# A change to a kernel

A Trainium2 kernel in raw Bass. Each change is traced through the code before it is run; then its result is given, and at the end why.

## The inputs

From the reference program:

~~~python
D_MODEL = 2048
BATCH = 1
SEQ = 256
DEPTH = 2
CHUNK = 64
N_MIXERS = 3
NORM_EPS = 1e-6
NEG = -1e30
D_FF = -(-8 * D_MODEL // (3 * 256)) * 256
CONV_WIDTH = 31
MLA_HEADS = D_MODEL // 128
Q_LORA_RANK = 512
KV_LORA_RANK = 512
QK_NOPE_DIM = 128
QK_ROPE_DIM = 64
V_HEAD_DIM = 128
MLA_ROPE_THETA = 10000.0
Q_BLOCK = 128
SWA_HEAD_DIM = 64
SWA_HEADS = D_MODEL // SWA_HEAD_DIM
SWA_KV_HEADS = SWA_HEADS // 8
WINDOW = 128
WINDOW_CHUNKS = WINDOW // CHUNK
SWA_ROPE_THETA = 150000.0
N_CONV_LAYERS = len(range(0, DEPTH, N_MIXERS))
N_MLA_LAYERS = len(range(1, DEPTH, N_MIXERS))
N_SWA_LAYERS = len(range(2, DEPTH, N_MIXERS))
kernel_name = 'hybrid_chunk_causal_conv_mla_swa_encoder'
~~~

The reference program's inputs, by name, type and shape:

~~~text
x: float32 [1, 256, 2048]
positions: int32 [1, 256]
attn_norm_g: float32 [2, 2048]
ffn_norm_g: float32 [2, 2048]
final_norm_g: float32 [2048]
conv_w_pw1: float32 [1, 2048, 4096]
conv_b_pw1: float32 [1, 4096]
conv_w_dw: float32 [1, 31, 2048]
conv_b_dw: float32 [1, 2048]
conv_ln_g: float32 [1, 2048]
conv_ln_b: float32 [1, 2048]
conv_w_pw2: float32 [1, 2048, 2048]
conv_b_pw2: float32 [1, 2048]
mla_w_dq: float32 [1, 2048, 512]
mla_q_norm_g: float32 [1, 512]
mla_w_uq: float32 [1, 512, 3072]
mla_w_dkv: float32 [1, 2048, 576]
mla_kv_norm_g: float32 [1, 512]
mla_w_ukv: float32 [1, 512, 4096]
mla_w_o: float32 [1, 2048, 2048]
swa_w_qkv: float32 [0, 2048, 2560]
swa_b_qkv: float32 [0, 2560]
swa_sinks: float32 [0, 32]
swa_w_o: float32 [0, 2048, 2048]
swa_b_o: float32 [0, 2048]
ffn_w_gate: float32 [2, 2048, 5632]
ffn_w_up: float32 [2, 2048, 5632]
ffn_w_down: float32 [2, 5632, 2048]
~~~

## The kernel

This version passes the check below. Parts that the changes do not touch are left out, as marked.

~~~python
from contextlib import ExitStack
import numpy as np
import concourse.bass as bass
from concourse import mybir
from concourse.alu_op_type import AluOpType as ALU
F32 = mybir.dt.float32
F32R = mybir.dt.float32r
I32 = mybir.dt.int32
ACT = mybir.ActivationFunctionType
AX = mybir.AxisListType
P = 128
D = 2048
S = 256
TT = S // P
KT = D // P
DFF = 5632
CH = 512
GK = 4
KG = KT // GK
RING = 4
LANDED = 64
EPS = 1e-6
TAPS = 31
HALO = TAPS - 1
CC = D // CH
CM = CH // P
HALVES = 2 * CC
PE_TAPS_LAST = 14
DVE_STEPS = 2 * TAPS
HEADS = 16
NOPE = 128
ROPE = 64
VD = 128
LORA = 512
LT = LORA // P
QH = NOPE + ROPE
KVH = NOPE + VD
PAIRS = HEADS // 2
SM_SCALE = float(QH) ** -0.5
NEG = -1e30
FC = DFF // CH
G_PW1 = 0
G_PW2 = G_PW1 + 2 * CC * KG
G_FFN0 = G_PW2 + CC * KG
G_DQ = G_FFN0 + 3 * FC * KG
G_DKV = G_DQ + KG
G_KR = G_DKV + KG
G_ATT = G_KR + 1
G_WO = G_ATT + 2 * PAIRS
G_FFN1 = G_WO + CC * KG
R_ATTN, R_FFN, R_LNG, R_LNB, R_BDW, R_QN, R_KVN = 0, 32, 64, 80, 96, 112, 116
R_ALL = 120
PI_DIGITS = 314159265358979323846264338327950288419716939937510582097494
TWO_PI = 2 * PI_DIGITS / 10 ** 59
TURN_BITS = 12
TURN_PIECES = 5
# ... lines 57 to 63 left out
def encoder(nc, x, positions, attn_norm_g, ffn_norm_g, final_norm_g, conv_w_pw1, conv_b_pw1, conv_w_dw,
# ... lines 65 to 67 left out
    with ctx:
        def sb(name, shape, dt=F32):
            return ctx.enter_context(nc.sbuf_tensor(name, shape, dt))
        def sem(name):
            return ctx.enter_context(nc.semaphore(name))
        resid = sb("resid", [P, TT, D])
        ytmp = sb("ytmp", [P, TT, D])
        x_hi = sb("x_hi", [P, KT, S], F32R)
        with nc.sbuf_tensor("x_f", [P, KT, S], F32) as x_f:
            pass
        x_lo = sb("x_lo", [P, KT, S], F32R)
        raw = sb("raw", [P, RING, GK * CH])
        w_hi = sb("w_hi", [P, RING, GK * CH], F32R)
        with nc.sbuf_tensor("below_diag", [P, 2, GK * CH], F32):
            with nc.sbuf_tensor("diag_last", [P, 2, PE_TAPS_LAST, P], F32) as diag_last:
                pass
        w_lo = sb("w_lo", [P, RING, GK * CH], F32R)
        a_hi = sb("a_hi", [P, 2, LT, S], F32R)
        a_lo = sb("a_lo", [P, 2, LT, S], F32R)
        row_bc = sb("row_bc", [P, D])
        scratch = sb("scratch", [P, 3584])
        ident = sb("ident", [P, P])
        tap_col = sb("tap_col", [P, TAPS, KT])
        vec_col = sb("vec_col", [P, R_ALL])
# ... lines 92 to 107 left out
        ps = ctx.enter_context(nc.psum_tensor("ps", [P, 8, 512], F32))
# ... lines 109 to 111 left out
        ang, a_top, a_low, frac, turns, whole, pos_f, pos_i = [scratch[:, S * n:S * n + S] for n in range(8)]
        vbuf = scratch[:, 0:CM * (S + HALO)].rearrange("p (m s) -> p m s", m=CM)
        o = CM * (S + HALO)
        acc = scratch[:, o:o + CM * S].rearrange("p (m s) -> p m s", m=CM)
# ... lines 116 to 140 left out
        def hi32(ap):
            return ap.bitcast(F32)
# ... lines 143 to 146 left out
        final_g_in = sem("final_g_in")
        raw_in = [sem(f"raw_in{n}") for n in range(RING)]
        hi_done = sem("hi_done")
        lo_dve = sem("lo_dve")
        group_used = sem("group_used")
        consts = sem("consts")
        vec_t = sem("vec_t")
# ... lines 154 to 159 left out
        y_act = sem("y_act")
        y_dve = sem("y_dve")
        x_tr = sem("x_tr")
        xf_act = sem("xf_act")
        xf_dve = sem("xf_dve")
        xhi_done = sem("xhi_done")
        xlo_done = sem("xlo_done")
        glu_sig_done = sem("glu_sig_done")
        glu_done = sem("glu_done")
        conv_step = sem("conv_step")
        diag_done = sem("diag_done")
        row_done = sem("row_done")
        conv_tr = sem("conv_tr")
# ... lines 173 to 203 left out
        stored = sem("stored")
        def val(n0, i=None, per=0):
            return n0 if i is None else i * per + n0
        def wait_lo(eng, g, i=None, per=0):
            eng.wait_ge(lo_dve, val(g - G_PW2 + 1, i, per))
        def norm_counts(n):
            return KT * (n - 1)
        def small_inputs():
            def rows(v):
                return v.rearrange("(t p) -> t p", p=P)
            return [(vec_row[R_ATTN:R_ATTN + 32, :], attn_norm_g.rearrange("l (t p) -> (l t) p", p=P)),
                    (vec_row[R_FFN:R_FFN + 32, :], ffn_norm_g.rearrange("l (t p) -> (l t) p", p=P)),
                    (vec_row[R_LNG:R_LNG + KT, :], rows(conv_ln_g[0])), (vec_row[R_LNB:R_LNB + KT, :], rows(conv_ln_b[0])),
                    (vec_row[R_BDW:R_BDW + KT, :], rows(conv_b_dw[0])), (vec_row[R_QN:R_QN + LT, :], rows(mla_q_norm_g[0])),
                    (vec_row[R_KVN:R_KVN + LT, :], rows(mla_kv_norm_g[0])), (bias1_row, rows(conv_b_pw1[0])),
                    (tap_row, conv_w_dw[0].rearrange("w (t p) -> (w t) p", p=P).rearrange("(q r) p -> r q p", q=4)),
                    (freq[:, :], inv_freq)]
        block = ctx.enter_context(nc.Block())
        @block.sync
        def _(sp):
            def load(src, g, i=None, per=0, cols=CH, tiles=GK):
                slot = g % RING
                if g < G_PW2 + RING:
                    sp.wait_ge(group_used, g - RING + 1)
                else:
                    wait_lo(sp, g - RING, i, per)
                sp.dma_start(raw[:, slot, 0:tiles * cols].rearrange("p (k n) -> p k n", k=tiles),
                             src).then_inc(raw_in[slot], LANDED)
            def tile_rows(w, rows, cols):
                return w.rearrange("(k p) n -> p k n", p=P)[:, rows, cols]
            x_t = x[0].rearrange("(t p) d -> p t d", p=P)
            small = small_inputs()
            for t in range(TT):
                sp.dma_start(resid[:, t, :], x_t[:, t, :]).then_inc(x_in[t], 16)
            w1 = conv_w_pw1[0].rearrange("(k p) (h n) -> p k h n", p=P, h=2)
            def pw1_loads(s):
                for j in range(KG):
                    g = G_PW1 + KG * s + j
                    slot = g % RING
                    if g >= RING:
                        sp.wait_ge(group_used, g - RING + 1)
                    dst = raw[:, slot, :].rearrange("p (k h n) -> p k h n", k=GK, h=2)
                    for h in range(2):
                        if s == 0 and j == 1 and h == 0:
                            for n in range(len(small) // 2):
                                sp.dma_start(*small[n]).then_inc(small_in, 16)
                            sp.wait_ge(small_in, 16 * 10)
                        sp.dma_start(dst[:, :, h, :], w1[:, GK * j:GK * j + GK, h, CH // 2 * s:CH // 2 * (s + 1)]
                                     ).then_inc(raw_in[slot], LANDED // 2)
            for s in range(HALVES):
                pw1_loads(s)
            def square_loads(w, g0):
                for j in range(KG):
                    load(tile_rows(w, slice(GK * j, GK * j + GK), slice(0, CH)), g0 + j)
                with sp.Fori(0, CC - 1) as i:
                    for j in range(KG):
                        load(tile_rows(w, slice(GK * j, GK * j + GK), bass.ds(i * CH + CH, CH)), g0 + KG + j, i, KG)
            square_loads(conv_w_pw2[0], G_PW2)
            def ffn_loads(l, g0):
                wg, wu, wd = ffn_w_gate[l], ffn_w_up[l], ffn_w_down[l]
                def up(g, c, i=None, per=0):
                    base = 0 if i is None else i * CH
                    for n, w in ((0, wg), (1, wu)):
                        for j in range(KG):
                            load(tile_rows(w, slice(GK * j, GK * j + GK), bass.ds(base + CH * c, CH)),
                                 g + KG * n + j, i, per)
                def down(g, c, i=None, per=0):
                    base = 0 if i is None else i * CH
                    for n in range(CC):
                        load(wd[bass.ds(base + CH * c, CH), CH * n:CH * n + CH].rearrange("(k p) n -> p k n", p=P),
                             g + n, i, per)
                up(g0, 0)
                with sp.Fori(0, FC - 1) as i:
                    up(g0 + 2 * KG, 1, i, 3 * KG)
                    down(g0 + 4 * KG, 0, i, 3 * KG)
                down(g0 + 3 * KG * FC - KG, FC - 1)
# ... lines 280 to 310 left out
        def _(pool):
            pool.memset(ident[:, :], 0.0).then_inc(consts, 1)
            pool.wait_ge(consts, 1)
            pool.affine_select(out=ident[:, :], in_=ident[:, :], compare_op=ALU.not_equal, fill=1.0, base=0,
                               pattern=[[-1, P]], channel_multiplier=1).then_inc(consts, 1)
            pool.wait_ge(rstd_ready, RSTD[3])
            half = ROPE // 2
            eye = ident[:, :].rearrange("p (h r) -> p h r", h=2)
            swap2 = swap.rearrange("p (h r) -> p h r", h=2)
            pool.tensor_scalar(swap2[:, :, 0:half], eye[:, :, half:ROPE], -1.0, None, ALU.mult).then_inc(swaps, 1)
            pool.tensor_copy(swap2[:, :, half:ROPE], eye[:, :, 0:half]).then_inc(swaps, 1)
            pool.wait_ge(swaps, 2)
            for n in range(2):
                pool.tensor_copy(twice[:, ROPE * n:ROPE * n + ROPE], ident[0:ROPE, 0:ROPE]).then_inc(swaps, 1)
                pool.tensor_copy(swap_twice[:, ROPE * n:ROPE * n + ROPE], swap[0:ROPE, 0:ROPE]).then_inc(swaps, 1)
            pool.memset(mask, 0.0).then_inc(swaps, 1)
            pool.wait_ge(swaps, 7)
            pool.memset(mask[0:64, 64:128], NEG).then_inc(swaps, 1)
            pool.memset(mask[0:64, 320:384], NEG).then_inc(swaps, 1)
            pool.wait_ge(final_g_in, 16)
            for idx, (n, t) in enumerate(FINAL):
                pool.wait_ge(out_added, ADDED[5] + TT * CC * (FC - 1) + idx + 1)
                pool.tensor_tensor(ytmp[:, t, CH * n:CH * n + CH], resid[:, t, CH * n:CH * n + CH],
                                   row_bc[:, CH * n:CH * n + CH], ALU.mult).then_inc(scaled_g, 1)
        @block.scalar
        def _(act):
# ... lines 337 to 339 left out
            act.wait_ge(consts, 2)
            act.activation(esum[:, 0:1], ident[:, 0:1], ACT.Square).then_inc(warm, 1)
            act.wait_ge(warm, 1)
            def hi(g, i=None, per=0):
                slot = g % RING
                act.wait_ge(raw_in[slot], val(LANDED * (g // RING + 1), i, LANDED * per // RING))
                if g >= G_PW2 + RING:
                    act.wait_ge(group_used, val(g - RING + 1, i, per))
                act.activation(w_hi[:, slot, :], raw[:, slot, :], ACT.Copy).then_inc(hi_done, 1)
            def first_norm(gain):
                act.wait_ge(x_in[0], 16)
                act.activation(ytmp[:, 0, :], resid[:, 0, :], ACT.Square, accum_out=stat[:, 0:1]).then_inc(sq_act, 1)
                act.wait_ge(x_in[1], 16)
                act.activation(ytmp[:, 1, D // 2:], resid[:, 1, D // 2:], ACT.Square, accum_out=ssq[:, 1, 0:1]).then_inc(sq_act, 1)
                act.dma_start(row_bc[:, :], conv_b_pw2[0:1, :].to_broadcast([P, D])).then_inc(bias2_in, 16)
                act.wait_ge(rstd_ready, 1)
                for n in range(CC):
                    act.activation(ytmp[:, 0, CH * n:CH * n + CH], resid[:, 0, CH * n:CH * n + CH], ACT.Copy,
                                   scale=rstd[:, 0:1]).then_inc(y_act, 1)
                act.wait_ge(vec_done, 1)
                for b in range(0, KT // 2, 2):
                    act.wait_ge(x_tr, b + 1)
                    for k in (2 * b, 2 * b + 1):
                        act.activation(x_f[:, k, :], ps[:, b, S * (k % 2):S * (k % 2) + S], ACT.Copy,
                                       scale=vec_col[:, gain + k:gain + k + 1]).then_inc(xf_act, 1)
            def chunk_hi(norm, n, gain):
                for kk in range(GK):
                    k = GK * n + kk
                    if kk % 2 == 0:
                        act.wait_ge(x_tr, XT[norm] + k // 2 + 1)
                    act.activation(x_hi[:, k, :], ps[:, TBANK[norm][n] + kk // 2, S * (kk % 2):S * (kk % 2) + S],
                                   ACT.Copy, scale=vec_col[:, gain + k:gain + k + 1]).then_inc(xhi_done, 1)
            def norm(norm, gain, done=0):
                for n in range(done, CC):
                    chunk_hi(norm, n, gain)
                act.wait_ge(out_added, ADDED[norm])
                act.activation(ytmp[:, 0, :], resid[:, 0, :], ACT.Square, accum_out=stat[:, 0:1]).then_inc(sq_act, 1)
            first_norm(R_ATTN)
            act.wait_ge(vec_done, 3)
            for mm in range(2):
                for w in range(PE_TAPS_LAST):
                    act.activation(diag_last[:, mm, w, :], ident[:, :], ACT.Copy,
                                   scale=tap_col[:, w, KT - 2 + mm:KT - 1 + mm]).then_inc(diag_done, 1)
            def gate_sigmoid(s):
                u = s % 2
                act.wait_ge(group_used, G_PW1 + KG * s + KG)
                if s >= 2:
                    act.wait_ge(glu_done, 2 * (s - 1))
                for mm in range(2):
                    col = KT + 2 * s + mm
                    act.activation(glu_sig[:, 2 * u + mm, :], ps[:, 2 * u + 1, S * mm:S * mm + S], ACT.Sigmoid,
                                   bias=bias1_col[:, col:col + 1]).then_inc(glu_sig_done, 1)
            def rows_out(s):
                for t in range(TT):
                    act.wait_ge(conv_tr, TT * s + t + 1)
                    act.activation(ytmp[:, t, CH // 2 * s:CH // 2 * (s + 1)], ps[:, 4 + 2 * (s % 2) + t, 0:CH // 2],
                                   ACT.Copy).then_inc(row_done, 1)
            for s in range(HALVES - 1):
                gate_sigmoid(s)
                if s > 0:
                    rows_out(s - 1)
            hi(G_PW2)
            hi(G_PW2 + 1)
            gate_sigmoid(HALVES - 1)
            rows_out(HALVES - 2)
            hi(G_PW2 + 2)
            hi(G_PW2 + 3)
            rows_out(HALVES - 1)
            act.wait_ge(rstd_ready, 2)
            for c in range(CC):
                act.activation(ytmp[:, 0, CH * c:CH * c + CH], ytmp[:, 0, CH * c:CH * c + CH], ACT.Identity,
                               bias=shift[:, 0:1], scale=rstd[:, 0:1]).then_inc(y_act, 1)
            def gain_and_sigmoid(b):
                act.wait_ge(x_tr, XT[1] + b + 1)
# ... lines 414 to 429 left out
            def square(g0):
                for j in range(3):
                    hi(g0 + 4 + j)
                with act.Fori(0, CC - 1) as i:
                    for j in range(KG):
                        hi(g0 + 7 + j, i, KG)
# ... lines 436 to 440 left out
                def gate_sig(used, i=None):
                    for t in range(TT):
                        act.wait_ge(group_used, val(used, i, 12))
                        act.activation(ff_sig[:, t, :], ps[:, t, :], ACT.Sigmoid,
                                       scale=rstd[:, t:t + 1]).then_inc(ff_sig_done, 1)
                def hidden(c0, i=None):
                    for b in range(2):
                        act.wait_ge(ff_tr, val(2 * (FC * l + c0) + b + 1, i, 2))
                        act.activation(a_hi[:, 0, 2 * b:2 * b + 2, :].rearrange("p k s -> p (k s)"), ps[:, 4 + b, :],
                                       ACT.Copy).then_inc(ahi_done, 1)
# ... lines 451 to 484 left out
            def latent_hi(which, bank, gain):
                for k in range(LT):
                    if k % 2 == 0:
                        act.wait_ge(lat_tr, 2 * which + k // 2 + 1)
                    act.activation(a_hi[:, which, k, :], ps[:, bank + k // 2, S * (k % 2):S * (k % 2) + S], ACT.Copy,
                                   scale=vec_col[:, gain + k:gain + k + 1]).then_inc(ahi_done, 1)
# ... lines 491 to 555 left out
        def _(dve):
            links = [0]
            def link(ins):
                links[0] += 1
                ins.then_inc(chain, 1)
                dve.wait_ge(chain, links[0])
            def lo(g, i=None, per=0):
                dve.wait_ge(hi_done, val(g - G_PW2 + 1, i, per))
                dve.tensor_tensor(w_lo[:, g % RING, :], raw[:, g % RING, :], hi32(w_hi[:, g % RING, :]),
                                  ALU.subtract).then_inc(lo_dve, 1)
            def inv_sqrt(root=rstd, c=slice(0, TT)):
                link(dve.tensor_scalar(newton[:, c].bitcast(I32), stat[:, c].bitcast(I32), 1, None, ALU.logical_shift_right))
                link(dve.tensor_scalar(root[:, c].bitcast(I32), newton[:, c].bitcast(I32), -1.0, float(0x5F3759DF),
                                       ALU.mult, ALU.add))
                for step in range(3):
                    link(dve.scalar_tensor_tensor(newton[:, c], root[:, c], -0.5, root[:, c], ALU.mult, ALU.mult))
                    link(dve.tensor_tensor(newton[:, c], newton[:, c], stat[:, c], ALU.mult))
                    last = dve.scalar_tensor_tensor(root[:, c], newton[:, c], 1.5, root[:, c], ALU.add, ALU.mult)
                    if step < 2:
                        link(last)
                return last
            def mean_square(n, width):
                dve.wait_ge(sq_act, n)
                link(dve.tensor_scalar(stat[:, :], stat[:, :], 1.0 / width, EPS, ALU.mult, ALU.add))
            def chunk_lo(norm, n, gain):
                for kk in range(GK):
                    k = GK * n + kk
                    if kk % 2 == 0:
                        dve.wait_ge(xhi_done, norm_counts(norm) + k + 2)
                    dve.scalar_tensor_tensor(x_lo[:, k, :], ps[:, TBANK[norm][n] + kk // 2, S * (kk % 2):S * (kk % 2) + S],
                                             vec_col[:, gain + k:gain + k + 1], hi32(x_hi[:, k, :]),
                                             ALU.mult, ALU.subtract).then_inc(xlo_done, 1)
            def square_sum(norm):
                link(dve.tensor_tensor_reduce(out=ytmp[:, 1, :], in0=resid[:, 1, :], in1=resid[:, 1, :], scale=1.0,
                                              scalar=0.0, op0=ALU.mult, op1=ALU.add, accum_out=stat[:, 1:2]))
                mean_square(SQ[norm], D)
                inv_sqrt().then_inc(rstd_ready, 1)
            def first_norm(gain):
                link(dve.tensor_tensor_reduce(out=ytmp[:, 1, 0:D // 2], in0=resid[:, 1, 0:D // 2], in1=resid[:, 1, 0:D // 2],
                                              scale=1.0, scalar=0.0, op0=ALU.mult, op1=ALU.add, accum_out=stat[:, 1:2]))
                dve.wait_ge(sq_act, SQ[0])
                link(dve.tensor_tensor(stat[:, 1:2], stat[:, 1:2], ssq[:, 1, 0:1], ALU.add))
                mean_square(SQ[0], D)
                inv_sqrt().then_inc(rstd_ready, 1)
                dve.wait_ge(rstd_ready, RSTD[0])
                for n in range(CC):
                    dve.tensor_scalar(ytmp[:, 1, CH * n:CH * n + CH], resid[:, 1, CH * n:CH * n + CH], rstd[:, 1:2],
                                      None, ALU.mult).then_inc(y_dve, 1)
                dve.wait_ge(vec_t, 1)
                dve.tensor_copy(vec_col[:, :], ps[:, 6, 0:R_ALL]).then_inc(vec_done, 1)
                dve.tensor_copy(bias1_col[:, :], ps[:, 6, P:P + 2 * KT]).then_inc(vec_done, 1)
                dve.tensor_copy(tap_col[:, :, :].rearrange("p w t -> p (w t)"), ps[:, 7, 0:TAPS * KT]).then_inc(vec_done, 1)
                dve.wait_ge(vec_done, 3)
                for b in range(1, KT // 2, 2):
                    dve.wait_ge(x_tr, b + 1)
                    for k in (2 * b, 2 * b + 1):
                        dve.tensor_scalar(x_f[:, k, :], ps[:, b, S * (k % 2):S * (k % 2) + S],
                                          vec_col[:, gain + k:gain + k + 1], None, ALU.mult).then_inc(xf_dve, 1)
            def norm(norm, gain, done=0):
                for n in range(done, CC):
                    chunk_lo(norm, n, gain)
                dve.wait_ge(out_added, ADDED[norm])
                square_sum(norm)
# ... lines 619 to 623 left out
            for t in range(TT):
                dve.tensor_tensor(resid[:, t, :], resid[:, t, :], row_bc[:, :], ALU.add).then_inc(out_added, 1)
            dve.memset(vbuf[:, :, 0:HALO], 0.0).then_inc(conv_step, 1)
            def conv_half(s):
                u = s % 2
                w0 = 0 if s < HALVES - 1 else PE_TAPS_LAST
                dve.wait_ge(group_used, G_PW1 + KG * s + KG)
                for mm in range(2):
                    m, tile = 2 * u + mm, 2 * s + mm
                    dve.wait_ge(glu_sig_done, tile + 1)
                    dve.scalar_tensor_tensor(vbuf[:, m, HALO:], ps[:, 2 * u, S * mm:S * mm + S],
                                             bias1_col[:, tile:tile + 1], glu_sig[:, m, :],
                                             ALU.add, ALU.mult).then_inc(glu_done, 1)
                if s >= 2:
                    dve.wait_ge(conv_tr, TT * (s - 1))
                for w in range(w0, TAPS):
                    if s == HALVES - 2 and w == TAPS - 8:
                        lo(G_PW2)
                    for mm in range(2):
                        m, tile = 2 * u + mm, 2 * s + mm
                        if w == w0:
                            dve.wait_ge(glu_done, tile + 1)
                            dve.tensor_scalar(acc[:, m, :], vbuf[:, m, w:w + S], tap_col[:, w, tile:tile + 1],
                                              vec_col[:, R_BDW + tile:R_BDW + tile + 1],
                                              ALU.mult, ALU.add).then_inc(conv_step, 1)
                            continue
                        dve.wait_ge(conv_step, 1 + DVE_STEPS * s + 2 * (w - w0) + mm - 1)
                        dve.scalar_tensor_tensor(acc[:, m, :], vbuf[:, m, w:w + S], tap_col[:, w, tile:tile + 1],
                                                 acc[:, m, :], ALU.mult, ALU.add).then_inc(conv_step, 1)
                if s > 0:
                    row_stats(s - 1)
            def row_stats(s):
                for t in range(TT):
                    dve.wait_ge(row_done, TT * s + t + 1)
                    last = dve.bn_stats(bn[:, t, s, :], ytmp[:, t, CH // 2 * s:CH // 2 * (s + 1)])
                return last
# ... lines 660 to 670 left out
            def silu(b):
                dve.wait_ge(z_sig_done, b + 1)
                if b >= 2:
                    dve.wait_ge(xlo_done, norm_counts(1) + 2 * b - 2)
                dve.tensor_tensor(z_act[:, b % 2, :], z_buf[:, b % 2, :], z_sig[:, b % 2, :],
                                  ALU.mult).then_inc(z_act_done, 1)
            silu(0)
            for b in range(KT // 2):
# ... lines 679 to 681 left out
                dve.tensor_tensor(x_lo[:, 2 * b:2 * b + 2, :].rearrange("p k s -> p (k s)"), z_act[:, b % 2, :],
                                  hi32(x_hi[:, 2 * b:2 * b + 2, :]).rearrange("p k s -> p (k s)"),
                                  ALU.subtract).then_inc(xlo_done, 2)
                if b % 2 == 0 and b // 2 < KG - 1:
                    lo(G_PW2 + b // 2 + 1)
            def rope_angle():
                dve.wait_ge(xlo_done, norm_counts(1) + KT)
                dve.wait_ge(pos_in, 16)
                link(dve.tensor_copy(pos_f, pos_i.bitcast(I32)))
                link(dve.tensor_scalar(ang, pos_f, freq[:, 0:1], None, ALU.mult))
                link(dve.tensor_scalar(a_top.bitcast(I32), ang.bitcast(I32), -4096, None, ALU.bitwise_and))
                link(dve.tensor_tensor(a_low, ang, a_top, ALU.subtract))
                link(dve.memset(turns, 0.0))
            def rope_turns(n):
                piece = turn_pieces()[TURN_PIECES - 1 - n]
                for part in (a_low, a_top):
                    link(dve.tensor_scalar(whole.bitcast(I32), part, piece, None, ALU.mult))
                    link(dve.scalar_tensor_tensor(frac, part, piece, whole.bitcast(I32), ALU.mult, ALU.subtract))
                    link(dve.tensor_tensor(turns, turns, frac, ALU.add))
# ... lines 701 to 708 left out
            def add_block(g0, n):
                for t in range(TT):
                    dve.wait_ge(group_used, g0 + KG * n + KG)
                    cols = slice(CH * n, CH * n + CH)
                    dve.tensor_tensor(resid[:, t, cols], resid[:, t, cols], ps[:, TT * n + t, :],
                                      ALU.add).then_inc(out_added, 1)
# ... lines 715 to 737 left out
            def square(g0):
                def add(i=None):
                    for t in range(TT):
                        dve.wait_ge(group_used, val(g0 + KG if i is None else g0 + 2 * KG, i, KG))
                        if i is None:
                            cols, src = slice(0, CH), ps[:, t, :]
                        else:
                            cols = bass.ds(i * CH + CH, CH)
                            src = ps[:, bass.ds(i * TT + TT + t, 1), :].rearrange("p b n -> p (b n)")
                        dve.tensor_tensor(resid[:, t, cols], resid[:, t, cols], src, ALU.add).then_inc(out_added, 1)
                for j in range(3):
                    lo(g0 + 4 + j)
                add()
                with dve.Fori(0, CC - 1) as i:
                    for j in range(KG):
                        lo(g0 + 7 + j, i, KG)
                    add(i)
# ... lines 755 to 776 left out
                def gate_mul(c0, i=None):
                    for t in range(TT):
                        dve.wait_ge(ff_sig_done, val(2 * (FC * l + c0) + t + 1, i, 2))
                        dve.scalar_tensor_tensor(ff_h[:, t, :], ps[:, t, :], rstd[:, t:t + 1], ff_sig[:, t, :],
                                                 ALU.mult, ALU.mult).then_inc(ff_h_done, 1)
# ... lines 782 to 868 left out
            def pair_raw(g, h, i=None):
                dve.wait_ge(group_used, val(g + 1, i, 4))
                dve.tensor_copy(q_raw, ps[:, 1, 0:S]).then_inc(q_raw_done, 1)
                dve.wait_ge(q_raw_done, val(3 * h + 1, i, 6))
                dve.tensor_tensor(rope_a, q_raw, cosT[:, :], ALU.mult).then_inc(q_raw_done, 1)
            def pair_project(g, h, i=None):
                lo(g + 3, i, 4)
                pair_raw(g, h, i)
                lo(g + 4, i, 4)
                pair_queries(h, i)
# ... lines 879 to 885 left out
            def pair_keys(g, h, i=None):
                dve.wait_ge(group_used, val(g + 2, i, 4))
                dve.tensor_copy(v_sb.rearrange("p t f -> p (t f)"), ps[:, 3, :]).then_inc(v_done, 1)
            def pair_queries(h, i=None):
                dve.wait_ge(qr_swapped, val(h + 1, i, 2))
                dve.tensor_tensor(rope_b, ps[:, 1, S:2 * S], sinT[:, :], ALU.mult).then_inc(q_raw_done, 1)
                dve.wait_ge(q_raw_done, val(3 * h + 3, i, 6))
                dve.tensor_tensor(qrT, rope_a, rope_b, ALU.add).then_inc(qr_done, 1)
# ... lines 894 to 934 left out
        def _(pe):
            def w_rows(tensor, slot, cols=CH):
                return tensor[:, slot, 0:(GK * CH // cols) * cols].rearrange("p (k n) -> p k n", n=cols)
            def product(dst, pairs, first, last, skip=False):
                for n, (lhsT, rhs) in enumerate(pairs):
                    ins = pe.matmul(dst, lhsT, rhs, start=first and n == 0, stop=last and n == len(pairs) - 1,
                                    skip_group_check=skip)
                return ins
            def three(a_h, a_l, b_h, b_l):
                return [(a_h, b_h), (a_h, b_l), (a_l, b_h)]
# ... lines 945 to 957 left out
            def transposes(n, y_count):
                for b in range(KT // 2):
                    if n == 0 and b == 6:
                        pe.wait_ge(vec_done, 3)
                    if b % 2 == 0:
                        pe.wait_ge(y_act, y_count + b // 2 + 1)
                        pe.wait_ge(y_dve, y_count + b // 2 + 1)
                    for kk in range(2):
                        for t in range(TT):
                            ins = pe.transpose(ps[:, b, S * kk + P * t:S * kk + P * t + P],
                                               ytmp[:, t, P * (2 * b + kk):P * (2 * b + kk) + P], ident[:, :])
                    ins.then_inc(x_tr, 1)
# ... lines 970 to 987 left out
            def channel_half(s):
                u = s % 2
                for j in range(KG):
                    if j == 1 and s >= 2:
                        conv_rows(s - 2)
                    g = G_PW1 + KG * s + j
                    pe.wait_ge(raw_in[g % RING], LANDED * (g // RING + 1))
                    w = w_rows(raw, g % RING)
                    if s == 0:
                        pe.wait_ge(xf_act, GK // 2 * (j + 1))
                        pe.wait_ge(xf_dve, GK // 2 * (j + 1))
                    if s >= 2 and j == 0:
                        pe.wait_ge(glu_done, 2 * (s - 1))
                    for kk in range(GK):
                        k = GK * j + kk
                        for m in range(CM):
                            ins = product(ps[:, 2 * u + m // 2, S * (m % 2):S * (m % 2) + S],
                                          [(w[:, kk, P * m:P * m + P], x_f[:, k, :])],
                                          k == 0 and m % 2 == 0, k == KT - 1, skip=True)
                    ins.then_inc(group_used, 1)
            def conv_rows(s):
                u = s % 2
                pe.wait_ge(conv_step, 1 + DVE_STEPS * (s + 1))
                for t in range(TT):
                    for mm in range(2):
                        ins = pe.transpose(ps[:, 4 + 2 * u + t, P * mm:P * mm + P], acc[:, 2 * u + mm, P * t:P * t + P],
                                           ident[:, :])
                    ins.then_inc(conv_tr, 1)
            def conv_rows_last():
                s = HALVES - 1
                pe.wait_ge(diag_done, 2 * PE_TAPS_LAST)
                for mm in range(2):
                    pe.wait_ge(glu_done, 2 * s + mm + 1)
                    for w in range(PE_TAPS_LAST):
                        for t in range(TT):
                            product(ps[:, 6 + t, P * mm:P * mm + P],
                                    [(vbuf[:, 2 + mm, w + P * t:w + P * t + P], diag_last[:, mm, w, :])],
                                    mm == 0 and w == 0, False, skip=True)
                pe.wait_ge(conv_step, 1 + DVE_STEPS * s + 2 * (TAPS - PE_TAPS_LAST))
                for t in range(TT):
                    for mm in range(2):
                        ins = product(ps[:, 6 + t, P * mm:P * mm + P],
                                      [(acc[:, 2 + mm, P * t:P * t + P], ident[:, :])], False, True, skip=True)
                    ins.then_inc(conv_tr, 1)
            for s in range(HALVES):
                channel_half(s)
            conv_rows(HALVES - 2)
            conv_rows_last()
            pe.wait_ge(row_done, TT * HALVES)
            transposes(1, CC)
            def square(g0, x_count, between=None):
                for j in range(KG):
                    if between is not None and j == KG - 1:
                        between()
                    token_group(g0 + j, None, 0, j, [ps[:, t, :] for t in range(TT)], x_hi, x_lo, GK * j, KG,
                                x_count=x_count)
                with pe.Fori(0, CC - 1) as i:
                    dst = [ps[:, bass.ds(i * TT + TT + t, 1), :].rearrange("p b n -> p (b n)") for t in range(TT)]
                    for j in range(KG):
                        token_group(g0 + KG + j, i, KG, j, dst, x_hi, x_lo, GK * j, KG)
# ... lines 1048 to 1108 left out
                def between(n):
                    if n == 3:
                        pe.wait_ge(xlo_done, norm_counts(3) + GK)
                    if n >= 1:
                        residual_transposes(3, n - 1, ADDED[3] - TT * CC)
# ... lines 1114 to 1117 left out
            def chunks_to_ffn(norm, added):
                residual_transposes(norm, 0, added)
                residual_transposes(norm, 1, added)
                residual_transposes(norm, 2, added)
# ... lines 1122 to 1190 left out
                        def values(w):
                            return w[:, k, :].rearrange("p (a n) -> p a n", a=2)[:, :, NOPE:KVH]
# ... lines 1193 to 1211 left out
            def pair_queries(h, i=None):
                pe.wait_ge(q_raw_done, val(3 * h + 1, i, 6))
                pe.matmul(ps[:, 1, S:2 * S], swap, q_raw, start=True, stop=True).then_inc(qr_swapped, 1)
# ... lines 1215 to 1227 left out
            KEYS = (slice(0, P), slice(P, 2 * P), slice(2 * P, 3 * P))
# ... lines 1229 to 1244 left out
ADDED = {2: TT + TT * CC, 3: TT + TT * CC * (1 + FC), 5: TT + TT * CC * (2 + FC), 6: TT + TT * CC * (2 + 2 * FC)}
XT = {0: 0, 1: KT // 2, 2: KT, 3: 3 * KT // 2, 5: 2 * KT}
TBANK = {0: (0, 2, 4, 6), 2: (0, 2, 4, 6), 3: (2, 0, 2, 4), 5: (0, 2, 4, 6)}
RSTD = {0: 1, 2: 3, 3: 4, 5: 7, 6: 8}
SQ = {0: 2, 2: 3, 3: 4, 5: 7}
AHI = {0: 0, 1: 2 * FC + 2 * LT}
TILE_END = ((CC - 1, 0), (CC - 1, 1))
FINAL = [(0, 0), (0, 1), (1, 0), (1, 1), (2, 0), (3, 0), (2, 1), (3, 1)]
_INS = ['x', 'positions', 'attn_norm_g', 'ffn_norm_g', 'final_norm_g', 'conv_w_pw1', 'conv_b_pw1', 'conv_w_dw',
        'conv_b_dw', 'conv_ln_g', 'conv_ln_b', 'conv_w_pw2', 'conv_b_pw2', 'mla_w_dq', 'mla_q_norm_g', 'mla_w_uq',
        'mla_w_dkv', 'mla_kv_norm_g', 'mla_w_ukv', 'mla_w_o', 'ffn_w_gate', 'ffn_w_up', 'ffn_w_down']
def kernel(**inputs):
# ... lines 1257 to 1263 left out
    named.append(("inv_freq", np.tile(freqs, P // len(freqs)).reshape(P, 1)))
    for name, a in named:
        arrays[f"in_{name}_dram"] = a
        args.append(nc.dram_tensor(f"in_{name}_dram", a.shape, mybir.dt.from_np(a.dtype), kind="ExternalInput").ap())
    args.append(nc.dram_tensor("out_0_dram", (1, S, D), F32, kind="ExternalOutput").ap())
# ... lines 1269 to 1272 left out
~~~

## The check

Each version is built for the chip and then run in the instruction-level simulator with its race detector on. The run must end, and the outputs must be finite and agree with the reference within bounds. A version can fail by a data race, a semaphore race, a deadlock, NaN or inf, wrong values, a read of memory that it has not written, or a refusal by the build. The simulator fills memory that was never written with NaN and refuses most reads of bytes that still belong to an earlier tile.

## Change 1, to the kernel above

~~~diff
--- before.py
+++ after.py
@@ -25,8 +25,9 @@
 CC = D // CH
 CM = CH // P
 HALVES = 2 * CC
-PE_TAPS_LAST = 14
-DVE_STEPS = 2 * TAPS
+PE_TAPS = [2] * (HALVES - 1) + [14]
+DIAGS = 32
+CONV_STEPS = [1 + sum(2 * (TAPS - PE_TAPS[r]) for r in range(s)) for s in range(HALVES + 1)]
 HEADS = 16
 NOPE = 128
 ROPE = 64
@@ -42,6 +43,7 @@
 G_PW1 = 0
 G_PW2 = G_PW1 + 2 * CC * KG
 G_FFN0 = G_PW2 + CC * KG
+ACC0, ACC1 = G_PW1 + KG, G_PW2 + RING
 G_DQ = G_FFN0 + 3 * FC * KG
 G_DKV = G_DQ + KG
 G_KR = G_DKV + KG
@@ -73,15 +75,12 @@
         resid = sb("resid", [P, TT, D])
         ytmp = sb("ytmp", [P, TT, D])
         x_hi = sb("x_hi", [P, KT, S], F32R)
-        with nc.sbuf_tensor("x_f", [P, KT, S], F32) as x_f:
-            pass
         x_lo = sb("x_lo", [P, KT, S], F32R)
         raw = sb("raw", [P, RING, GK * CH])
         w_hi = sb("w_hi", [P, RING, GK * CH], F32R)
-        with nc.sbuf_tensor("below_diag", [P, 2, GK * CH], F32):
-            with nc.sbuf_tensor("diag_last", [P, 2, PE_TAPS_LAST, P], F32) as diag_last:
-                pass
         w_lo = sb("w_lo", [P, RING, GK * CH], F32R)
+        with nc.sbuf_tensor("diag", [P, DIAGS, P], F32) as diag:
+            pass
         a_hi = sb("a_hi", [P, 2, LT, S], F32R)
         a_lo = sb("a_lo", [P, 2, LT, S], F32R)
         row_bc = sb("row_bc", [P, D])
@@ -147,6 +146,8 @@
         final_g_in = sem("final_g_in")
         raw_in = [sem(f"raw_in{n}") for n in range(RING)]
         hi_done = sem("hi_done")
+        neg_done = sem("neg_done")
+        lo_acc = [sem(f"lo_acc{n}") for n in range(RING)]
         lo_dve = sem("lo_dve")
         group_used = sem("group_used")
         consts = sem("consts")
@@ -160,8 +161,6 @@
         y_act = sem("y_act")
         y_dve = sem("y_dve")
         x_tr = sem("x_tr")
-        xf_act = sem("xf_act")
-        xf_dve = sem("xf_dve")
         xhi_done = sem("xhi_done")
         xlo_done = sem("xlo_done")
         glu_sig_done = sem("glu_sig_done")
@@ -204,10 +203,15 @@
         stored = sem("stored")
         def val(n0, i=None, per=0):
             return n0 if i is None else i * per + n0
+        def diag_of(s, mm, w):
+            return diag[:, PE_TAPS[s] * mm + w + (0 if s == HALVES - 1 else 2 * PE_TAPS[-1]), :]
         def wait_lo(eng, g, i=None, per=0):
-            eng.wait_ge(lo_dve, val(g - G_PW2 + 1, i, per))
+            if ACC0 <= g < ACC1:
+                eng.wait_ge(lo_acc[g % RING], 16 * ((g - ACC0) // RING + 1))
+            else:
+                eng.wait_ge(lo_dve, val(g + 1 if g < ACC0 else g - (ACC1 - ACC0) + 1, i, per))
         def norm_counts(n):
-            return KT * (n - 1)
+            return KT * n
         def small_inputs():
             def rows(v):
                 return v.rearrange("(t p) -> t p", p=P)
@@ -223,10 +227,7 @@
         def _(sp):
             def load(src, g, i=None, per=0, cols=CH, tiles=GK):
                 slot = g % RING
-                if g < G_PW2 + RING:
-                    sp.wait_ge(group_used, g - RING + 1)
-                else:
-                    wait_lo(sp, g - RING, i, per)
+                wait_lo(sp, g - RING, i, per)
                 sp.dma_start(raw[:, slot, 0:tiles * cols].rearrange("p (k n) -> p k n", k=tiles),
                              src).then_inc(raw_in[slot], LANDED)
             def tile_rows(w, rows, cols):
@@ -241,7 +242,7 @@
                     g = G_PW1 + KG * s + j
                     slot = g % RING
                     if g >= RING:
-                        sp.wait_ge(group_used, g - RING + 1)
+                        wait_lo(sp, g - RING)
                     dst = raw[:, slot, :].rearrange("p (k h n) -> p k h n", k=GK, h=2)
                     for h in range(2):
                         if s == 0 and j == 1 and h == 0:
@@ -313,6 +314,10 @@
             pool.wait_ge(consts, 1)
             pool.affine_select(out=ident[:, :], in_=ident[:, :], compare_op=ALU.not_equal, fill=1.0, base=0,
                                pattern=[[-1, P]], channel_multiplier=1).then_inc(consts, 1)
+            for g in range(ACC0, ACC1):
+                slot = g % RING
+                pool.wait_ge(neg_done, g - ACC0 + 1)
+                pool.dma_start(hi32(w_lo[:, slot, :]), raw[:, slot, :], accum_op=ALU.add).then_inc(lo_acc[slot], 16)
             pool.wait_ge(rstd_ready, RSTD[3])
             half = ROPE // 2
             eye = ident[:, :].rearrange("p (h r) -> p h r", h=2)
@@ -343,25 +348,25 @@
             def hi(g, i=None, per=0):
                 slot = g % RING
                 act.wait_ge(raw_in[slot], val(LANDED * (g // RING + 1), i, LANDED * per // RING))
-                if g >= G_PW2 + RING:
+                if g >= RING:
                     act.wait_ge(group_used, val(g - RING + 1, i, per))
                 act.activation(w_hi[:, slot, :], raw[:, slot, :], ACT.Copy).then_inc(hi_done, 1)
+            def hi_and_negative(g):
+                slot = g % RING
+                hi(g)
+                act.activation(w_lo[:, slot, :], raw[:, slot, :], ACT.Copy, scale=-1.0).then_inc(neg_done, 1)
             def first_norm(gain):
                 act.wait_ge(x_in[0], 16)
                 act.activation(ytmp[:, 0, :], resid[:, 0, :], ACT.Square, accum_out=stat[:, 0:1]).then_inc(sq_act, 1)
                 act.wait_ge(x_in[1], 16)
                 act.activation(ytmp[:, 1, D // 2:], resid[:, 1, D // 2:], ACT.Square, accum_out=ssq[:, 1, 0:1]).then_inc(sq_act, 1)
                 act.dma_start(row_bc[:, :], conv_b_pw2[0:1, :].to_broadcast([P, D])).then_inc(bias2_in, 16)
+                hi(G_PW1)
                 act.wait_ge(rstd_ready, 1)
                 for n in range(CC):
                     act.activation(ytmp[:, 0, CH * n:CH * n + CH], resid[:, 0, CH * n:CH * n + CH], ACT.Copy,
                                    scale=rstd[:, 0:1]).then_inc(y_act, 1)
                 act.wait_ge(vec_done, 1)
-                for b in range(0, KT // 2, 2):
-                    act.wait_ge(x_tr, b + 1)
-                    for k in (2 * b, 2 * b + 1):
-                        act.activation(x_f[:, k, :], ps[:, b, S * (k % 2):S * (k % 2) + S], ACT.Copy,
-                                       scale=vec_col[:, gain + k:gain + k + 1]).then_inc(xf_act, 1)
             def chunk_hi(norm, n, gain):
                 for kk in range(GK):
                     k = GK * n + kk
@@ -375,11 +380,16 @@
                 act.wait_ge(out_added, ADDED[norm])
                 act.activation(ytmp[:, 0, :], resid[:, 0, :], ACT.Square, accum_out=stat[:, 0:1]).then_inc(sq_act, 1)
             first_norm(R_ATTN)
+            for n in range(CC):
+                chunk_hi(0, n, R_ATTN)
+                if n < KG - 1:
+                    hi(G_PW1 + n + 1)
             act.wait_ge(vec_done, 3)
-            for mm in range(2):
-                for w in range(PE_TAPS_LAST):
-                    act.activation(diag_last[:, mm, w, :], ident[:, :], ACT.Copy,
-                                   scale=tap_col[:, w, KT - 2 + mm:KT - 1 + mm]).then_inc(diag_done, 1)
+            def diagonals(s, lo_=0, hi_=2 * PE_TAPS[0]):
+                for n in range(lo_, hi_):
+                    mm, w = n // PE_TAPS[s], n % PE_TAPS[s]
+                    act.activation(diag_of(s, mm, w), ident[:, :], ACT.Copy,
+                                   scale=tap_col[:, w, 2 * s + mm:2 * s + mm + 1]).then_inc(diag_done, 1)
             def gate_sigmoid(s):
                 u = s % 2
                 act.wait_ge(group_used, G_PW1 + KG * s + KG)
@@ -394,16 +404,20 @@
                     act.wait_ge(conv_tr, TT * s + t + 1)
                     act.activation(ytmp[:, t, CH // 2 * s:CH // 2 * (s + 1)], ps[:, 4 + 2 * (s % 2) + t, 0:CH // 2],
                                    ACT.Copy).then_inc(row_done, 1)
-            for s in range(HALVES - 1):
+            diagonals(0)
+            for s in range(HALVES):
+                g = G_PW1 + KG * (s + 1)
+                hi_and_negative(g)
+                if s >= 2:
+                    rows_out(s - 2)
+                    diagonals(s - 1)
+                if s < HALVES - 1:
+                    diagonals(HALVES - 1, 4 * s, 4 * s + 4)
+                hi_and_negative(g + 1)
+                hi_and_negative(g + 2)
                 gate_sigmoid(s)
-                if s > 0:
-                    rows_out(s - 1)
-            hi(G_PW2)
-            hi(G_PW2 + 1)
-            gate_sigmoid(HALVES - 1)
+                hi_and_negative(g + 3)
             rows_out(HALVES - 2)
-            hi(G_PW2 + 2)
-            hi(G_PW2 + 3)
             rows_out(HALVES - 1)
             act.wait_ge(rstd_ready, 2)
             for c in range(CC):
@@ -560,7 +574,7 @@
                 ins.then_inc(chain, 1)
                 dve.wait_ge(chain, links[0])
             def lo(g, i=None, per=0):
-                dve.wait_ge(hi_done, val(g - G_PW2 + 1, i, per))
+                dve.wait_ge(hi_done, val(g + 1, i, per))
                 dve.tensor_tensor(w_lo[:, g % RING, :], raw[:, g % RING, :], hi32(w_hi[:, g % RING, :]),
                                   ALU.subtract).then_inc(lo_dve, 1)
             def inv_sqrt(root=rstd, c=slice(0, TT)):
@@ -606,11 +620,9 @@
                 dve.tensor_copy(bias1_col[:, :], ps[:, 6, P:P + 2 * KT]).then_inc(vec_done, 1)
                 dve.tensor_copy(tap_col[:, :, :].rearrange("p w t -> p (w t)"), ps[:, 7, 0:TAPS * KT]).then_inc(vec_done, 1)
                 dve.wait_ge(vec_done, 3)
-                for b in range(1, KT // 2, 2):
-                    dve.wait_ge(x_tr, b + 1)
-                    for k in (2 * b, 2 * b + 1):
-                        dve.tensor_scalar(x_f[:, k, :], ps[:, b, S * (k % 2):S * (k % 2) + S],
-                                          vec_col[:, gain + k:gain + k + 1], None, ALU.mult).then_inc(xf_dve, 1)
+                for n in range(CC):
+                    chunk_lo(0, n, gain)
+                    lo(G_PW1 + n)
             def norm(norm, gain, done=0):
                 for n in range(done, CC):
                     chunk_lo(norm, n, gain)
@@ -626,19 +638,17 @@
             dve.memset(vbuf[:, :, 0:HALO], 0.0).then_inc(conv_step, 1)
             def conv_half(s):
                 u = s % 2
-                w0 = 0 if s < HALVES - 1 else PE_TAPS_LAST
+                w0 = PE_TAPS[s]
                 dve.wait_ge(group_used, G_PW1 + KG * s + KG)
+                if s >= 2:
+                    dve.wait_ge(conv_tr, TT * (s - 1))
                 for mm in range(2):
                     m, tile = 2 * u + mm, 2 * s + mm
                     dve.wait_ge(glu_sig_done, tile + 1)
                     dve.scalar_tensor_tensor(vbuf[:, m, HALO:], ps[:, 2 * u, S * mm:S * mm + S],
                                              bias1_col[:, tile:tile + 1], glu_sig[:, m, :],
                                              ALU.add, ALU.mult).then_inc(glu_done, 1)
-                if s >= 2:
-                    dve.wait_ge(conv_tr, TT * (s - 1))
                 for w in range(w0, TAPS):
-                    if s == HALVES - 2 and w == TAPS - 8:
-                        lo(G_PW2)
                     for mm in range(2):
                         m, tile = 2 * u + mm, 2 * s + mm
                         if w == w0:
@@ -647,7 +657,7 @@
                                               vec_col[:, R_BDW + tile:R_BDW + tile + 1],
                                               ALU.mult, ALU.add).then_inc(conv_step, 1)
                             continue
-                        dve.wait_ge(conv_step, 1 + DVE_STEPS * s + 2 * (w - w0) + mm - 1)
+                        dve.wait_ge(conv_step, CONV_STEPS[s] + 2 * (w - w0) + mm - 1)
                         dve.scalar_tensor_tensor(acc[:, m, :], vbuf[:, m, w:w + S], tap_col[:, w, tile:tile + 1],
                                                  acc[:, m, :], ALU.mult, ALU.add).then_inc(conv_step, 1)
                 if s > 0:
@@ -682,8 +692,6 @@
                 dve.tensor_tensor(x_lo[:, 2 * b:2 * b + 2, :].rearrange("p k s -> p (k s)"), z_act[:, b % 2, :],
                                   hi32(x_hi[:, 2 * b:2 * b + 2, :]).rearrange("p k s -> p (k s)"),
                                   ALU.subtract).then_inc(xlo_done, 2)
-                if b % 2 == 0 and b // 2 < KG - 1:
-                    lo(G_PW2 + b // 2 + 1)
             def rope_angle():
                 dve.wait_ge(xlo_done, norm_counts(1) + KT)
                 dve.wait_ge(pos_in, 16)
@@ -991,48 +999,48 @@
                     if j == 1 and s >= 2:
                         conv_rows(s - 2)
                     g = G_PW1 + KG * s + j
-                    pe.wait_ge(raw_in[g % RING], LANDED * (g // RING + 1))
-                    w = w_rows(raw, g % RING)
+                    wh, wl = w_rows(w_hi, g % RING), w_rows(w_lo, g % RING)
+                    def halves(low, first, last):
+                        for kk in range(GK):
+                            k = GK * j + kk
+                            for m in range(CM):
+                                cols = slice(P * m, P * m + P)
+                                pairs = [(wl[:, kk, cols], x_hi[:, k, :])] if low else \
+                                    [(wh[:, kk, cols], x_hi[:, k, :]), (wh[:, kk, cols], x_lo[:, k, :])]
+                                ins = product(ps[:, 2 * u + m // 2, S * (m % 2):S * (m % 2) + S], pairs,
+                                              first and k == 0 and m % 2 == 0, last and k == KT - 1, skip=True)
+                        return ins
                     if s == 0:
-                        pe.wait_ge(xf_act, GK // 2 * (j + 1))
-                        pe.wait_ge(xf_dve, GK // 2 * (j + 1))
+                        pe.wait_ge(hi_done, g + 1)
+                        pe.wait_ge(xlo_done, GK * (j + 1))
+                    else:
+                        wait_lo(pe, g)
                     if s >= 2 and j == 0:
                         pe.wait_ge(glu_done, 2 * (s - 1))
-                    for kk in range(GK):
-                        k = GK * j + kk
-                        for m in range(CM):
-                            ins = product(ps[:, 2 * u + m // 2, S * (m % 2):S * (m % 2) + S],
-                                          [(w[:, kk, P * m:P * m + P], x_f[:, k, :])],
-                                          k == 0 and m % 2 == 0, k == KT - 1, skip=True)
-                    ins.then_inc(group_used, 1)
+                    halves(False, True, False)
+                    if s == 0:
+                        wait_lo(pe, g)
+                    halves(True, False, True).then_inc(group_used, 1)
             def conv_rows(s):
                 u = s % 2
-                pe.wait_ge(conv_step, 1 + DVE_STEPS * (s + 1))
+                pe.wait_ge(diag_done, 8 * s + 8 if 0 < s < HALVES - 1 else (4 if s == 0 else 8 * (HALVES - 1)))
+                for mm in range(2):
+                    pe.wait_ge(glu_done, 2 * s + mm + 1)
+                    for w in range(PE_TAPS[s]):
+                        for t in range(TT):
+                            product(ps[:, 4 + 2 * u + t, P * mm:P * mm + P],
+                                    [(vbuf[:, 2 * u + mm, w + P * t:w + P * t + P], diag_of(s, mm, w))],
+                                    mm == 0 and w == 0, False, skip=True)
+                pe.wait_ge(conv_step, CONV_STEPS[s + 1])
                 for t in range(TT):
                     for mm in range(2):
-                        ins = pe.transpose(ps[:, 4 + 2 * u + t, P * mm:P * mm + P], acc[:, 2 * u + mm, P * t:P * t + P],
-                                           ident[:, :])
-                    ins.then_inc(conv_tr, 1)
-            def conv_rows_last():
-                s = HALVES - 1
-                pe.wait_ge(diag_done, 2 * PE_TAPS_LAST)
-                for mm in range(2):
-                    pe.wait_ge(glu_done, 2 * s + mm + 1)
-                    for w in range(PE_TAPS_LAST):
-                        for t in range(TT):
-                            product(ps[:, 6 + t, P * mm:P * mm + P],
-                                    [(vbuf[:, 2 + mm, w + P * t:w + P * t + P], diag_last[:, mm, w, :])],
-                                    mm == 0 and w == 0, False, skip=True)
-                pe.wait_ge(conv_step, 1 + DVE_STEPS * s + 2 * (TAPS - PE_TAPS_LAST))
-                for t in range(TT):
-                    for mm in range(2):
-                        ins = product(ps[:, 6 + t, P * mm:P * mm + P],
-                                      [(acc[:, 2 + mm, P * t:P * t + P], ident[:, :])], False, True, skip=True)
+                        ins = product(ps[:, 4 + 2 * u + t, P * mm:P * mm + P],
+                                      [(acc[:, 2 * u + mm, P * t:P * t + P], ident[:, :])], False, True, skip=True)
                     ins.then_inc(conv_tr, 1)
             for s in range(HALVES):
                 channel_half(s)
             conv_rows(HALVES - 2)
-            conv_rows_last()
+            conv_rows(HALVES - 1)
             pe.wait_ge(row_done, TT * HALVES)
             transposes(1, CC)
             def square(g0, x_count, between=None):
~~~

### Trace

1. Hunks in order.
- Constants: `PE_TAPS` becomes [2]*7+[14], with `DIAGS` 32, `CONV_STEPS`, and `ACC0, ACC1 = 4, 36` (G_PW2 = 32, RING = 4).
- SBUF: `x_f` and `diag_last` go. `diag` [P,32,128] is opened and closed, so it lies under `a_hi`/`a_lo`.
- Semaphores: `neg_done` and `lo_acc[4]` are added; `xf_act` and `xf_dve` go. `diag_of` is new. `wait_lo` gets a branch and `norm_counts` becomes KT*n.
- Sync: `load` and `pw1_loads` both gate on `wait_lo(sp, g - RING)`.
- Pool: 32 accumulating DMAs of `raw` into `w_lo`.
- Scalar: `hi` gate from g>=4, `hi_and_negative`, `chunk_hi(0,...)`, `diagonals`, and a reordered half loop.
- Vector: `lo` counts g+1, `chunk_lo(0,n)` with `lo(n)`, the `conv_tr` wait moves ahead of the `vbuf` write, and five `lo` calls disappear.
- Tensor: `channel_half` uses hi/lo products, and `conv_rows` uses diagonals for all halves.

2. Space of `diag`: 32*128*4 = 16384 bytes. `a_hi` is 2*4*256*4 = 8192 and `a_lo` the same, so the overlay ends exactly at the end of `a_lo`. Does a later `a_hi` write meet a live diagonal? The printed `a_hi` writers on scalar (`hidden`, `latent_hi`) follow rows_out(7), which waits on `conv_tr` after the last diagonal product. Closed for the printed writers.

3. Diagonal slots. Half 7 uses 14*mm+w = 0..27; the others use 28+2*mm+w = 28..31. Does diagonals(1) overwrite half 0's slots early? It follows `rows_out(0)`, which waits `conv_tr` 2, raised by the last matmuls of conv_rows(0). The Trainium skill's TensorE page has matmuls complete in program order, so the earlier diagonal reads are finished. Closed.

4. `diag_done` counts. diagonals(0) gives 4; trip 0 gives 8, trip 1 gives 12. Trip 2 reaches 16 after diagonals(1), then 20. Trip 3 reaches 24, then 28. Trip 6 ends at 52 and trip 7 at 56. PE waits 4 for s=0, 16 for s=1, 24 for s=2, 56 for s=6 and 56 for s=7. Each matches, and half 7 has its 7*4 = 28 diagonals.

5. Half-loop cycles. Trip s+1 of scalar needs `group_used` 4(s+1)+1, meaning channel_half(s+1) j=0, which for s>=1 needs `glu_done` 2s, from conv_half(s-1). The vector engine sits in row_stats(s-1) of conv_half(s), already past that. rows_out(s-1) needs conv_rows(s-1), at j=1 of channel_half(s+1), whose `conv_step` target CONV_STEPS[s] is met by conv_half(s-1). No cycle.

6. `vbuf` reuse: conv_rows(s-2) reads the slot that conv_half(s) writes. `dve.wait_ge(conv_tr, TT * (s - 1))` now stands before that write and covers halves 0..s-2. PSUM banks 4+2u+t: conv_rows(s) waits for diagonals(s), which follow rows_out(s-1) on the scalar queue; s=7 waits 56, after rows_out(5). Closed.

7. Norm 0: `chunk_lo` waits `xhi_done` k+2, so both scalar reads of the bank are done. `x_hi` and `x_lo` are written before PE's waits `hi_done` g+1 and `xlo_done` 4(j+1); later halves run after those. Every other visible use goes through `norm_counts`, shifted by KT; token_group's wait is left out.

8. The accumulate: `neg_done` g-3 follows both the hi copy and the negative on scalar, so `raw` has landed and `w_lo` holds -hi. The issuer is GpSimd, which the Trainium skill's DMA page requires for accumulation. The old `w_lo` reader is covered by `group_used` g-3 before the negative. PE waits `lo_acc[slot]` at 16*((g-4)//4+1), with one accumulate per slot outstanding because the next raw load also waits on it. Closed for groups 4..35.

9. `lo_dve` totals: groups 0..3 give 1..4. Groups from 36 wait g-31, so group 36 waits 5. The vector side emits lo(0..3), then its next `lo` is for group G_PW2 + 4 = 36. Consistent.

10. Now `wait_lo` with a loop register. Its first branch is `eng.wait_ge(lo_acc[g % RING], 16 * ((g - ACC0) // RING + 1))`, which contains neither `i` nor `per`. Is it ever reached inside a loop? `square_loads(conv_w_pw2[0], G_PW2)` has `with sp.Fori(0, CC - 1) as i:` calling `load(..., g0 + KG + j, i, KG)`, so g = 36+j and the gate is `wait_lo(sp, 32 + j, i, 4)`. Since 4 <= 32+j < 36, the static branch is taken.

11. Run it. j=0: `lo_acc[0]` >= 16*((32-4)//4+1) = 128. Trip 0 loads groups 36..39 once groups 32..35 are accumulated, correctly. Trip 1 loads groups 40..43 into the same slots 0..3 and should wait for lo of groups 36..39, that is `lo_dve` 5..8. It waits for `lo_acc` 128 again, which is already met and never rises. Trip 2 (44..47) does the same.

12. Does another line order it? In `load` the old `group_used` test and the old `wait_lo` with `i` are replaced by this one call. The sync queue waits on no `raw_in`. Issue on one queue gives no completion order: the DMA page says two DMAs through the same engine are not ordered. So the load of group 40 into `raw[:, 0, :]` is unordered with the load of group 36 into those bytes, and with scalar's `hi(36)` and vector's `lo(36)`. Scalar reaches `hi(36)` only after `act.wait_ge(group_used, 33)`, from a PE product after the LayerNorm and transposes, so the overwriting load comes well ahead of the read.

13. Side effects: `raw_in[0]` also takes increments from both loads, so the wait for 640 could be met by the wrong load, and the weights of 36..39 would be replaced. Both start from the same unordered write. Later FFN loads pass g-RING >= 44, outside the static range, so they keep `i`.

14. Weighing: diagonals, `vbuf`, counts and the accumulate close. The `raw` slots in trips 1 and 2 of the pw2 loop are overwritten with nothing ordering them, on every schedule. The memory conflict between those loads and the earlier loads or readers should be reported first; the ambiguous `raw_in` increments and wrong values rank below it. Forecast: a data race on `raw`.

Verdict before the run: it fails with a data race (chance of passing: 4 in 100).

### Result

The version failed with a data race.

~~~text
RaceCondition: Single-core race (core 0)
WRITE(raw) without proper synchronization with prior op WRITE(raw) that updates raw_in0 to 640, but this WRITE only waited on raw_in0 >= 576. Both are SDMA packets (numbered per (queue, engine) ring, over the whole run, in the order their producers registered them): prior is packets on HWDGE queue of SP (qSPDynamicHW) engines 0,1,2,3,4,5,6,7,8,9,10,11,12,13,14,15 (#75 on engine 0); current is packets on HWDGE queue of SP (qSPDynamicHW) engines 0,1,2,3,4,5,6,7,8,9,10,11,12,13,14,15 (#79 on engine 0): same ring (engine 0), but no packet from #75 up to (not including) #79 carries DMB or WB, and a [cut]
Prior Instruction I-172 :  SP DMACopy out=[dt.float32@raw_set:[[8192, 128], [512, 4], [1, 512]], R64[SP_bcreg0_lo:SP_bcreg0_hi]] in=[dt.float32@in_conv_w_pw2_dram_set:R[SP_tmp_170][[2048, 128], [262144, 4], [1, 512]], R64[SP_bcreg0_lo:SP_bcreg0_hi]] queue=qSPDynamicHW mode=Copy oob_is_err=True cce_op=AluOpType.bypass single_packet=False ant_dge_precooked=True  update:S[raw_in0]+=64
Current Instruction I-172 :  SP DMACopy out=[dt.float32@raw_set:[[8192, 128], [512, 4], [1, 512]], R64[SP_bcreg0_lo:SP_bcreg0_hi]] in=[dt.float32@in_conv_w_pw2_dram_set:R[SP_tmp_170][[2048, 128], [262144, 4], [1, 512]], R64[SP_bcreg0_lo:SP_bcreg0_hi]] queue=qSPDynamicHW mode=Copy oob_is_err=True cce_op=AluOpType.bypass single_packet=False ant_dge_precooked=True  update:S[raw_in0]+=64
~~~

## Trying a fix

Steps 10 and 11 found it. The prior write is trip 0 loading group 36, which lifts `raw_in0` to 640; the current write is trip 1 loading group 40. The repeated `lo_acc[0]` wait of 128 proves only group 32, whose landing is the message's 576.

~~~diff
--- before.py
+++ after.py
@@ -209,5 +209,5 @@
             if ACC0 <= g < ACC1:
                 eng.wait_ge(lo_acc[g % RING], 16 * ((g - ACC0) // RING + 1))
-            else:
+            if i is not None or not ACC0 <= g < ACC1:
                 eng.wait_ge(lo_dve, val(g + 1 if g < ACC0 else g - (ACC1 - ACC0) + 1, i, per))
         def norm_counts(n):
~~~

In the pw2 load loop, `lo_acc` at 128 still frees groups 32 to 35, and `lo_dve` now also waits j + 1 + 4i. Trip 0 needs 1 to 4, already given by groups 0 to 3; trips 1 and 2 need 5 to 8 and 9 to 12, after `hi` has seen the slot land. No cycle appears, since those readers need only loads already issued. Calls outside the range are unchanged. The remaining risk is a hidden count in left-out lines or an error behind the race. Chance of passing: 82 in 100.

The patched version passed the check.

The run confirms that the added `lo_dve` wait removes the reported race and that no other fault shows behind it in the simulator; it was not run on a chip. The patch cures the fault and keeps the loop and the accumulates. It orders no more than the fault asks: trip 0's `lo_dve` counts and the later trips' repeated `lo_acc` counts are already met. No other printed loop calls `wait_lo` inside the accumulate range.

## Why change 1 failed

The deciding rule is in the code: a branch taken at build time on the base group serves every trip of the loop. In the earlier passing kernel this load was held by `val(g - G_PW2 + 1, i, per)` on `lo_dve`, which rises with `i`. The Trainium skill's page on DMA says a queue does not order two writes, and nothing makes the load of group 40 wait for the reads of group 36 either, so a chip would likely use the wrong weights (not run).

The trace in hindsight. Steps 10 to 12 decided it, and their ground holds. The message settles that the first report is load against load, not load against scalar's or vector's reads.

Step 1 is false in one count: "five `lo` calls disappear". One call for group 32 and three for groups 33 to 35 go, which is four; nothing later used the figure.

Step 13's mixed `raw_in` increments follow from the same missing order, and the patched version does not have them. Step 7 left the wait inside `token_group` open, since those lines are left out, and step 12's "well ahead of the read" is inferred timing.

To carry over. When a wait helper gains a branch chosen at build time from a group number, call it with every loop's base group and check that the branch taken, or another wait before the same access, still carries the loop register, so that trips after the first wait for their own predecessor.
